# A change to a kernel

A Trainium2 kernel in Tile. Each change is traced through the code before it is run; then its result is given, and at the end why.

## The inputs

From the reference program:

~~~python
D_MODEL = 1024
BATCH = 1
SEQ = 512
DEPTH = 1
N_MEM = 256
GRID_W = 64
HY_W = 512
NA_HEADS = 8
NA_HEAD_DIM = 64
NA_W = NA_HEADS * NA_HEAD_DIM
NA_WIN_ROWS = 8
NA_WIN_COLS = 16
SC_W = 512
XA_HEADS = 4
XA_HEAD_DIM = D_MODEL // XA_HEADS
D_FF = 2816
HY_ORDER = 2
HY_EMB = 33
HY_HIDDEN = 64
HY_FAST_DECAY = 0.3
HY_SLOW_DECAY = 1.5
HY_TARGET = 1e-2
N_BRANCH = 3
EPS = 1e-6
PROJ_W = 3 * HY_W + 3 * NA_W + 3 * SC_W + N_BRANCH * D_MODEL
kernel_name = "hybrid_hyena_natten_shortconv_encoder"
_drawn_inputs = setup_inputs
def setup_inputs(seed: int = 0) -> dict:
    key = jax.random.key(seed)
    ks = jax.random.split(key, 24)
    def nrm(k, shape, scale):
        return jax.random.normal(k, shape, jnp.float32) * scale
    return {
        "x": nrm(ks[0], (BATCH, SEQ, D_MODEL), 1.0),
        "mem": nrm(ks[1], (BATCH, N_MEM, D_MODEL), 1.0),
        "norm_gains": 1.0 + nrm(ks[2], (DEPTH, 6, D_MODEL), 0.05),
        "mem_norm": 1.0 + nrm(ks[3], (DEPTH, D_MODEL), 0.05),
        "w_in": nrm(ks[4], (DEPTH, D_MODEL, PROJ_W), D_MODEL ** -0.5),
        "gate_bias": nrm(ks[5], (DEPTH, N_BRANCH, D_MODEL), 0.02),
        "hy_short_w": nrm(ks[6], (DEPTH, 3, 3 * HY_W), 3 ** -0.5),
        "hy_w1": nrm(ks[7], (DEPTH, HY_EMB, HY_HIDDEN), HY_EMB ** -0.5),
        "hy_b1": nrm(ks[8], (DEPTH, HY_HIDDEN), 0.02),
        "hy_w2": nrm(ks[9], (DEPTH, HY_HIDDEN, HY_HIDDEN), HY_HIDDEN ** -0.5),
        "hy_b2": nrm(ks[10], (DEPTH, HY_HIDDEN), 0.02),
        "hy_w3": nrm(ks[11], (DEPTH, HY_HIDDEN, 2 * HY_ORDER * HY_W), 0.05 * HY_HIDDEN ** -0.5),
        "hy_freq": 1.0 + nrm(ks[12], (DEPTH, 2, HY_HIDDEN), 0.05),
        "hy_bias": nrm(ks[13], (DEPTH, HY_ORDER, HY_W), 0.1),
        "na_rpb": nrm(ks[14], (DEPTH, NA_HEADS, 2 * NA_WIN_ROWS - 1, 2 * NA_WIN_COLS - 1), 0.02),
        "sc_conv_w": nrm(ks[15], (DEPTH, 3, SC_W), 3 ** -0.5),
        "w_branch": nrm(ks[16], (DEPTH, N_BRANCH, HY_W, D_MODEL), HY_W ** -0.5),
        "w_out": nrm(ks[17], (DEPTH, D_MODEL, D_MODEL), D_MODEL ** -0.5),
        "xa_wq": nrm(ks[18], (DEPTH, D_MODEL, D_MODEL), D_MODEL ** -0.5),
        "xa_wkv": nrm(ks[19], (DEPTH, D_MODEL, 2 * D_MODEL), D_MODEL ** -0.5),
        "xa_wo": nrm(ks[20], (DEPTH, D_MODEL, D_MODEL), D_MODEL ** -0.5),
        "ffn_up": nrm(ks[21], (DEPTH, D_MODEL, 2 * D_FF), D_MODEL ** -0.5),
        "ffn_conv": nrm(ks[22], (DEPTH, 3, 2 * D_FF), 3 ** -0.5),
        "ffn_down": nrm(ks[23], (DEPTH, D_FF, D_MODEL), D_FF ** -0.5),
    }
def setup_inputs(seed=0):
    import zlib
    import numpy as np
    out = dict(_drawn_inputs(seed))
    spreads = {}
    factors = {'gate_bias': 8.0, 'hy_b1': 8.0, 'hy_b2': 8.0, 'hy_freq': 8.0, 'na_rpb': 26.761}
    for name, (base, spread) in spreads.items():
        noise = np.random.default_rng([zlib.crc32(name.encode()), seed]).standard_normal(out[name].shape)
        drawn = base * np.exp(spread * noise) if base else spread * noise
        out[name] = __import__('jax').numpy.asarray(drawn.astype(out[name].dtype))
    for name, factor in factors.items():
        out[name] = (out[name] * factor).astype(out[name].dtype)
    return out
~~~

## The kernel

This version passes the check below. Parts that the changes do not touch are left out, as marked.

~~~python
from contextlib import ExitStack
import concourse.bass as bass
from concourse import mybir
F32 = mybir.dt.float32
F32R = mybir.dt.float32r
ACT = mybir.ActivationFunctionType
ALU = mybir.AluOpType
AX = mybir.AxisListType
PSUM = bass.MemoryType.PSUM
P = 128
L = 512
D = 1024
M = 256
KD = D // P
CH = 512
FF = 2816
KF = FF // P
EPS = 1e-6
PI = 3.1415925
G0, G2, G4, GM = 0, 8, 16, 24
GB = 32
HYW = GB + 24
SCW = HYW + 36
FFW = SCW + 12
NCOL = FFW + 132
def f(ap):
    return ap.bitcast(F32)
def rev(ap):
    pat = [list(q) for q in ap.ap]
    step, n = pat[-1]
    pat[-1] = [-step, n]
    return bass.AP(ap.tensor, ap.offset + (n - 1) * step, pat)
def shaped(ap, offset, *dims):
    return bass.AP(ap.tensor, ap.offset + offset, [list(ap.ap[0])] + [list(q) for q in dims])
class Trunk:
    def __init__(self, ctx, tc, d, dump=None):
        self.ctx, self.tc, self.nc, self.d = ctx, tc, tc.nc, d
        self.dump = dump or (lambda *a: None)
        self.blocks, self.share = 0, 0
        self.base = ctx.enter_context(tc.tile_pool(name="base", bufs=1))
        self.dram = ctx.enter_context(tc.tile_pool(name="scratch", bufs=1, space=bass.MemoryType.DRAM))
        self.psum = ctx.enter_context(tc.tile_pool(name="psum", bufs=1, space=PSUM))
    def pool(self, name, **kw):
        return self.tc.tile_pool(name=name, bufs=1, reuse_waits="tile", **kw)
    def mm_bank(self):
        return self.psum.tile([P, 512], F32, tag="mm", bufs=4, name="mm")
    def aux_bank(self):
        return self.psum.tile([P, 512], F32, tag="aux", bufs=4, name="aux")
    def tmp(self, tag, shape=(P, 512), bufs=2, dtype=F32):
        return self.base.tile(list(shape), dtype, tag=tag, bufs=bufs, name=tag)
    def high(self, out, in_, scale=1.0):
        self.nc.scalar.activation(out=out, in_=in_, func=ACT.Copy, bias=0.0, scale=scale)
    def low(self, out, in_, high, eng=None):
        (eng or self.nc.vector).tensor_tensor(out=out, in0=in_, in1=f(high), op=ALU.subtract)
    def split(self, out_h, out_l, in_):
        self.high(out_h, in_)
        self.low(out_l, in_, out_h)
    def mm3(self, out, a, b, first, last):
        (ah, al), (bh, bl) = a, b
        mm = self.nc.tensor.matmul
        mm(out, ah, bh, start=first, stop=False)
        mm(out, ah, bl, start=False, stop=False)
        mm(out, al, bh, start=False, stop=last)
    def block(self, src):
        b = self.base
        raw = b.tile([P, 1024], F32, tag="wr", bufs=3, name="wr")
        self.nc.sync.dma_start(out=raw[:], in_=src)
        h = b.tile([P, 1024], F32R, tag="wh", bufs=4, name="wh")
        lo = b.tile([P, 1024], F32R, tag="wl", bufs=4, name="wl")
        self.high(h[:], raw[:])
        self.low(lo[:], raw[:], h[:], self.nc.gpsimd if self.turn() else None)
        return h, lo
    def turn(self):
        self.blocks += 1
        return self.share and self.blocks % self.share == 0
    def colvec(self, c):
        return self.cols[:, c : c + 1]
    def constants(self):
        nc, b, d = self.nc, self.base, self.d
        self.cols = b.tile([P, NCOL], F32, name="cols")
        nc.sync.dma_start(out=self.cols[:], in_=d["cols"])
        self.ident = b.tile([P, P], F32, name="ident")
        nc.sync.dma_start(out=self.ident[:], in_=d["ident"])
        self.ones = b.tile([P, P], F32, name="ones")
        nc.vector.memset(self.ones[:], 1.0)
        self.half = b.tile([P, 4], F32, name="half")
        nc.vector.memset(self.half[:], -0.5)
    def rstd(self, ssq, n, eng=None):
        nc = self.nc
        r = self.tmp("rstd", (P, 4), bufs=4)
        (eng or nc.gpsimd).tensor_scalar(out=r[:, :n], in0=ssq, scalar1=1.0 / D, scalar2=EPS, op0=ALU.mult, op1=ALU.add)
        q = self.tmp("rstq", (P, 4), bufs=4)
        nc.gpsimd.tensor_tensor(out=q[:, :n], in0=r[:, :n], in1=self.half[:, :n], op=ALU.pow)
        return q
    def norm_columns(self, pool, src, n, gcol, name, keep):
        nc = self.nc
        nt = n // P
        raws, tot = [], None
        for k in range(KD):
            raw = pool.tile([P, n], F32, tag="nc_raw", bufs=KD, name="nc_raw")
            nc.sync.dma_start(out=raw[:], in_=src[:, k, :])
            sq = pool.tile([P, n], F32, tag="nc_sq", bufs=4, name="nc_sq")
            nc.scalar.activation(out=sq[:], in_=raw[:], func=ACT.Square)
            raws.append(raw)
            if k:
                nc.vector.tensor_tensor(out=sq[:], in0=sq[:], in1=tot[:], op=ALU.add)
            tot = sq
        ps = self.aux_bank()
        for j in range(nt):
            nc.tensor.matmul(ps[:, j : j + 1], tot[:, j * P : (j + 1) * P], self.ones[:, 0:1], start=j == 0, stop=j == nt - 1)
        r = self.rstd(ps[:, :nt], nt, nc.vector)
        bc = self.aux_bank()
        dg = pool.tile([P, nt, P], F32, name="diag")
        nc.vector.tensor_tensor(out=dg[:], in0=shaped(self.ident[:], 0, [0, nt], [1, P]), in1=shaped(r[:], 0, [1, nt], [0, P]),
                                op=ALU.mult)
        nc.tensor.matmul(bc[:, :n], self.ones[:], dg[:].rearrange("p a b -> p (a b)"), start=True, stop=True)
        hs, ls = [], []
        for k in range(KD):
            t = pool.tile([P, n], F32, tag="nc_sq", bufs=4, name="nc_t")
            nc.vector.scalar_tensor_tensor(
                out=t[:], in0=raws[k][:], scalar=self.colvec(gcol + k), in1=bc[:, :n], op0=ALU.mult, op1=ALU.mult
            )
            h = keep.tile([P, n], F32R, tag=name + "h", bufs=KD, name=name + "h")
            lo = keep.tile([P, n], F32R, tag=name + "l", bufs=KD, name=name + "l")
            self.split(h[:], lo[:], t[:])
            hs.append(h)
            ls.append(lo)
        return hs, ls
    def project(self, src, x, n=L):
        h, lo = self.block(src)
        ps = self.mm_bank()
        for k in range(KD):
            c = slice(k * P, (k + 1) * P)
            self.mm3(ps[:, :n], (h[:, c], lo[:, c]), (x[0][k][:], x[1][k][:]), k == 0, k == KD - 1)
        return ps
    def conv3(self, out, ps, col):
        nc = self.nc
        w0, w1, w2 = col
        nc.scalar.activation(out=out, in_=ps, func=ACT.Copy, bias=0.0, scale=self.colvec(w1))
        nc.vector.scalar_tensor_tensor(
            out=out[:, 1:L], in0=ps[:, 0 : L - 1], scalar=self.colvec(w0), in1=out[:, 1:L], op0=ALU.mult, op1=ALU.add
        )
        nc.vector.scalar_tensor_tensor(
            out=out[:, 0 : L - 1], in0=ps[:, 1:L], scalar=self.colvec(w2), in1=out[:, 0 : L - 1], op0=ALU.mult, op1=ALU.add
        )
    def sine(self, pool, ps, rows, bcol, fcol, name):
        nc, v = self.nc, self.nc.vector
        a, t, n = (pool.tile([rows, L], F32, tag="sin" + s, bufs=1, name=name) for s in "atn")
# ... lines 149 to 159 left out
    def filter_net(self, pool, keep):
        nc, d = self.nc, self.d
        sm = pool.tile([P, 4], F32, name="hysmall")
        nc.sync.dma_start(out=sm[:], in_=d["hy_small"])
        self.small = sm
        z = pool.tile([33, L], F32, name="z")
        nc.sync.dma_start(out=z[:], in_=d["z"])
        w1 = pool.tile([33, 64], F32, name="w1")
        nc.sync.dma_start(out=w1[:], in_=d["hy_w1"])
        w2 = pool.tile([64, P], F32, name="w2")
        nc.sync.dma_start(out=w2[:], in_=d["hy_w2"])
        ps = self.aux_bank()
        nc.tensor.matmul(ps[:64, :], w1[:], z[:], start=True, stop=True)
        h1 = self.sine(pool, ps[:64, :], 64, 0, 1, "sa")
        ps = self.aux_bank()
        nc.tensor.matmul(ps[:], w2[:], h1[:], start=True, stop=True)
        h2 = self.sine(pool, ps[:], P, 2, 3, "sb")
        hs = keep.tile([P, L], F32R, name="h2s")
# ... lines 178 to 180 left out
    def filters(self, pool, hs):
        nc, d = self.nc, self.d
        mats = {}
        for n in ("cos", "sin"):
            raw = pool.tile([P, 1024], F32, tag="fraw", bufs=1, name="fraw")
            nc.sync.dma_start(out=raw[:], in_=d["hy_" + n])
            h, lo = (pool.tile([P, 4, 256], F32R, name=n + s) for s in "hl")
            self.split(h[:], lo[:], raw[:].rearrange("p (a b) -> p a b", a=4))
            mats[n] = (h, lo)
        self.kd = self.dram.tile([2, 4, P, 2, 2, 256], F32, name="kd")
        for o in range(2):
            raw = pool.tile([P, 1024], F32, tag="fraw", bufs=1, name="fraw")
            nc.sync.dma_start(out=raw[:], in_=d["hy_w3"][o])
            bias = pool.tile([1, CH], F32, tag="od", bufs=2, name="hybias")
            nc.sync.dma_start(out=bias[:], in_=d["hy_bias"][:, o, :])
            w3a = pool.tile([P, 1024], F32R, name="w3a")
            w3b = pool.tile([P, 1024], F32R, name="w3b")
# ... lines 198 to 202 left out
            for t in range(4):
                dec = pool.tile([P, CH], F32, tag="dec", bufs=2, name="dec")
                nc.sync.dma_start(out=dec[:], in_=d["decay"][:, t, :])
                part = []
                for way in range(2):
# ... lines 208 to 212 left out
                    e = pool.tile([P, CH], F32, tag="hfb%d" % way, bufs=2, name="hfb")
# ... lines 214 to 217 left out
                for n, op in (("a", ALU.add), ("b", ALU.subtract)):
                    s = pool.tile([P, CH], F32, tag="ab" + n, bufs=1, name="ab" + n)
# ... lines 220 to 222 left out
                    h = pool.tile([P, CH], F32R, tag="h" + n, bufs=4, name="h" + n)
                    lo = pool.tile([P, CH], F32R, tag="l" + n, bufs=4, name="l" + n)
                    self.split(h[:], lo[:], s[:])
                    ab[n, t] = (h[:], lo[:])
            for ft in range(2):
                kt = [pool.tile([P, 2, 2, 256], F32, tag="kt", bufs=2, name="kt") for _ in range(2)]
                for ri, (n, m) in enumerate((("a", "cos"), ("b", "sin"))):
# ... lines 230 to 237 left out
                    od = pool.tile([P, CH], F32, tag="od", bufs=2, name="od")
# ... lines 239 to 250 left out
    def hyena_consts(self, pool):
        nc, d = self.nc, self.d
        self.phi = {}
        for n in ("fp", "fm", "ip", "im"):
            raw = self.base.tile([P, 1024], F32, tag="wr", bufs=3, name="wr")
            nc.sync.dma_start(out=raw[:], in_=d["hy_" + n])
            h, lo = (pool.tile([P, 1024], F32R, name=n + s) for s in "hl")
            self.split(h[:], lo[:], raw[:])
            self.phi[n] = (h, lo)
    def hyena_project(self, pool, c, x):
        got = []
        for part in range(3):
            for i in range(2):
                blk = part * 4 + 2 * c + i
                ps = self.project(self.d["w_in"][blk], x)
                t = pool.tile([P, L], F32, tag="vx%d" % part, bufs=4, name="vx%d" % part)
                self.conv3(t[:], ps[:], [HYW + tap * 12 + blk for tap in range(3)])
                got.append(t)
        return got[0:2], got[2:4], got[4:6]
    def long_conv(self, pool, c, o, v, gate):
        nc = self.nc
        sh = pool.tile([P, 4, 256], F32R, tag="sh", bufs=1, name="sh")
        sl = pool.tile([P, 4, 256], F32R, tag="sl", bufs=1, name="sl")
        for i in range(2):
            s = pool.tile([P, 2, 256], F32, tag="sfold", bufs=2, name="sfold")
# ... lines 276 to 285 left out
        for ft in range(4):
            k = pool.tile([P, 2, 256], F32, tag="kst", bufs=5, name="kst")
# ... lines 288 to 299 left out
            a, b = (pool.tile([P, 2, 256], F32, tag="cm" + s, bufs=2, name="cm" + s) for s in "ab")
            nc.vector.tensor_tensor(out=a[:], in0=pm3, in1=k[:], op=ALU.mult)
            nc.vector.tensor_tensor(out=b[:], in0=pm3, in1=shaped(k[:], 256, [-256, 2], [1, 256]), op=ALU.mult)
            y = pool.tile([P, 2, 256], F32, tag="cy", bufs=2, name="cy")
            nc.gpsimd.tensor_tensor(out=y[:, 0, :], in0=a[:, 0, :], in1=a[:, 1, :], op=ALU.subtract)
            nc.vector.tensor_tensor(out=y[:, 1, :], in0=b[:, 0, :], in1=b[:, 1, :], op=ALU.add)
            h = pool.tile([P, 2, 256], F32R, tag="yh", bufs=4, name="yh")
            lo = pool.tile([P, 2, 256], F32R, tag="yl", bufs=4, name="yl")
# ... lines 308 to 310 left out
        for i in range(2):
# ... lines 312 to 321 left out
            ws = pool.tile([P, 256], F32, tag="ws", bufs=2, name="ws")
            self.high(ws[:], uw[:, 256:512])
            y = pool.tile([P, 512], F32, tag="yc", bufs=2, name="yc")
# ... lines 325 to 327 left out
    def short_conv(self, pool, x):
        nc = self.nc
        out = []
        for i in range(4):
            pc = self.project(self.d["w_in"][28 + i], x)
            cg = pool.tile([P, L], F32, tag="scc", bufs=1, name="scc")
            self.high(cg[:], pc[:])
            px = self.project(self.d["w_in"][32 + i], x)
            cx = pool.tile([P, L], F32, tag="scx", bufs=1, name="scx")
            nc.vector.tensor_tensor(out=cx[:], in0=px[:], in1=cg[:], op=ALU.mult)
            t = pool.tile([P, L], F32, tag="sct", bufs=1, name="sct")
            self.conv3(t[:], cx[:], [SCW + tap * 4 + i for tap in range(3)])
            pb = self.project(self.d["w_in"][24 + i], x)
            y = pool.tile([P, L], F32, tag="yc", bufs=4, name="yc")
# ... lines 342 to 344 left out
    BASES = (0, 8, 24, 32)
    def values(self, pool, x):
        nc = self.nc
        banks = [self.mm_bank() for _ in range(4)]
        for kp in range(4):
# ... lines 350 to 356 left out
        vd = self.dram.tile([8, 64, CH], F32, name="vd")
        for j in range(4):
            t = pool.tile([P, CH], F32, tag="npt", bufs=2, name="vraw")
# ... lines 360 to 362 left out
        for b in range(4):
            for j in range(2):
                t = pool.tile([P, CH], F32, tag="v", bufs=8, name="v")
# ... lines 366 to 368 left out
    def natten(self, pool, yp, x):
        nc, d = self.nc, self.d
        mask = pool.tile([P, 3, 32], F32, name="mask")
# ... lines 372 to 374 left out
        for hp in range(4):
            pq = self.project(d["w_in"][12 + hp], x)
            qs = []
            for e in range(2):
                own, oth = slice(64 * e, 64 * e + 64), slice(64 - 64 * e, 128 - 64 * e)
                qa = pool.tile([P, L], F32R, tag="qa", bufs=4, name="qa")
# ... lines 381 to 387 left out
            for e in range(2):
                own, oth = slice(64 * e, 64 * e + 64), slice(64 - 64 * e, 128 - 64 * e)
                ka = pool.tile([P, L], F32R, tag="ka", bufs=4, name="ka")
                kb = pool.tile([P, L], F32R, tag="kb", bufs=4, name="kb")
# ... lines 392 to 399 left out
            for e in range(2):
                h = 2 * hp + e
                g = pool.tile([P, 8, 48], F32, tag="rpb", bufs=2, name="rpb")
# ... lines 403 to 405 left out
                for i, x0 in enumerate((16, 8, 0)):
                    t = pool.tile([P, 8, 32], F32, tag="gm%d" % i, bufs=2, name="gm")
# ... lines 408 to 411 left out
                for bp in range(2):
# ... lines 413 to 419 left out
                    s = pool.tile([P, 2, 256], F32, tag="nas", bufs=2, name="nas")
# ... lines 421 to 431 left out
                    pt = pool.tile([P, 512], F32, tag="npt", bufs=2, name="npt")
# ... lines 433 to 441 left out
            hi, lo = (yp.tile([P, L], F32R, tag="yb" + q, bufs=4, name="yb" + q) for q in "hl")
# ... lines 443 to 447 left out
        return out
    def softmax(self, pool, out, s, scale):
        nc = self.nc
        nm, sm, rs = (self.tmp("smx" + q, (P, 2), bufs=4) for q in "msr")
        nc.vector.tensor_reduce(out=nm[:], in_=s[:], axis=AX.X, op=ALU.max, negate=True)
        if scale != 1.0:
            nc.vector.tensor_scalar(out=nm[:], in0=nm[:], scalar1=scale, scalar2=None, op0=ALU.mult)
        for i in range(2):
            nc.scalar.activation(out=out[:, i, :], in_=s[:, i, :], func=ACT.Exp, bias=nm[:, i : i + 1], scale=scale,
                                 accum_out=sm[:, i : i + 1])
        nc.vector.reciprocal(out=rs[:], in_=sm[:])
        for i in range(2):
            nc.vector.tensor_scalar(out=out[:, i, :], in0=out[:, i, :], scalar1=rs[:, i : i + 1], scalar2=1.0,
                                    op0=ALU.mult, op1=ALU.mult)
    def split_tiles(self, pool, name, ys):
        out = []
        for y in ys:
            h, lo = (pool.tile([P, L], F32R, tag=name + q, bufs=4, name=name + q) for q in "hl")
            self.split(h[:], lo[:], y[:])
            out.append((h[:], lo[:]))
        return out
    def gate(self, pool, b, dt, x, tag, bufs):
        ps = self.project(self.d["w_in"][36 + 8 * b + dt], x)
        g = pool.tile([P, L], F32, tag=tag, bufs=bufs, name=tag)
        self.nc.scalar.activation(out=g[:], in_=ps[:], func=ACT.Sigmoid, bias=self.colvec(GB + 8 * b + dt), scale=1.0)
        return g
    def branch(self, w, i, y):
        ps = self.mm_bank()
        for k in range(4):
            c = slice(i * 512 + k * P, i * 512 + (k + 1) * P)
            self.mm3(ps[:], (w[0][:, c], w[1][:, c]), y[k], k == 0, k == 3)
        return ps
    def merge_first(self, pool, dp, x, ya, yc):
# ... lines 481 to 486 left out
        gc = [self.gate(pool, 2, 2 * dp + i, x, "gtmp", 2) for i in range(2)]
        w = self.block(self.d["w_branch"][dp, 2])
        for i in range(2):
            ps = self.branch(w, i, yc)
            nc.vector.tensor_tensor(out=gc[i][:], in0=ps[:], in1=gc[i][:], op=ALU.mult)
            nc.gpsimd.tensor_tensor(out=gs[i][:], in0=gs[i][:], in1=gc[i][:], op=ALU.add)
        gb = [self.gate(pool, 1, 2 * dp + i, x, "gmid", 4) for i in range(2)]
        return gs, gb
    def merge_last(self, mp, dp, first, yb):
        nc = self.nc
        gs, gb = first
        out = []
        w = self.block(self.d["w_branch"][dp, 1])
        for i in range(2):
            ps = self.branch(w, i, yb)
            nc.vector.tensor_tensor(out=gb[i][:], in0=ps[:], in1=gb[i][:], op=ALU.mult)
            nc.vector.tensor_tensor(out=gs[i][:], in0=gs[i][:], in1=gb[i][:], op=ALU.add)
            h, lo = (mp.tile([P, L], F32R, tag="m" + q, bufs=KD, name="m" + q) for q in "hl")
            self.split(h[:], lo[:], gs[i][:])
            out.append((h, lo))
        return out
    def token_product(self, wres, src, lhs, after):
        w = {}
        for kp in range(4):
            w[0, kp] = self.block(src[0, kp])
        for kp in range(4):
            raw = self.base.tile([P, 1024], F32, tag="wr", bufs=3, name="wr")
            self.nc.sync.dma_start(out=raw[:], in_=src[1, kp])
            h, lo = (wres.tile([P, 1024], F32R, tag="wres" + q, bufs=4, name="wres") for q in "hl")
            self.split(h[:], lo[:], raw[:])
            w[1, kp] = (h, lo)
        for j in range(4):
            js = slice(j * P, (j + 1) * P)
            banks = []
            for n in range(2):
                ps = self.mm_bank()
                for k in range(KD):
                    c = slice((k % 2) * 512, (k % 2 + 1) * 512)
                    self.mm3(ps[:], tuple(q[:, js] for q in lhs[k]), tuple(q[:, c] for q in w[n, k // 2]), k == 0, k == KD - 1)
                banks.append(ps)
            after(j, banks)
    def gain(self, i):
        g = self.res.tile([P, D], F32, tag="gb", bufs=2, name="gb")
        self.nc.sync.dma_start(out=g[:], in_=self.d["gains"][i].partition_broadcast(P))
        return g
    def square_sum(self, acc, in_, junk):
        self.nc.scalar.activation(out=junk, in_=in_, func=ACT.Square, accum_out=acc)
    def post_norm(self, j, banks, gain):
        nc = self.nc
        acc = self.tmp("ssqp", (P, 2), bufs=4)
        t = self.res.tile([P, D], F32, tag="nt", bufs=2, name="nt")
        for n in range(2):
            self.square_sum(acc[:, n : n + 1], banks[n][:], t[:, n * 512 : (n + 1) * 512])
        tot = self.tmp("ssqt", (P, 1), bufs=4)
        nc.gpsimd.tensor_tensor(out=tot[:], in0=acc[:, 0:1], in1=acc[:, 1:2], op=ALU.add)
        r = self.rstd(tot[:], 1)
        for n in range(2):
            c = slice(n * 512, (n + 1) * 512)
            nc.vector.scalar_tensor_tensor(out=t[:, c], in0=banks[n][:], scalar=r[:, 0:1], in1=gain[:, c],
                                           op0=ALU.mult, op1=ALU.mult)
        nc.vector.tensor_tensor(out=self.xr[j][:], in0=self.xr[j][:], in1=t[:], op=ALU.add)
    def pre_norm(self, j, gain, ht):
        nc = self.nc
        x = self.xr[j]
        acc = self.tmp("ssqx", (P, 1), bufs=4)
        t = self.res.tile([P, D], F32, tag="nt", bufs=2, name="nt")
        self.square_sum(acc[:], x[:], t[:])
        r = self.rstd(acc[:], 1)
        nc.vector.scalar_tensor_tensor(out=t[:], in0=x[:], scalar=r[:, 0:1], in1=gain[:], op0=ALU.mult, op1=ALU.mult)
        js = slice((j % 2) * P, (j % 2 + 1) * P)
        h, lo = ht[j // 2]
        for q in range(2):
            tr = self.aux_bank()
            for k in range(4):
                c = q * 512 + k * P
                nc.tensor.transpose(tr[:, k * P : (k + 1) * P], t[:, c : c + P], self.ident[:])
            t3 = tr[:].rearrange("p (a b) -> p a b", a=4)
            self.split(h[:, 4 * q : 4 * q + 4, js], lo[:, 4 * q : 4 * q + 4, js], t3)
    def halves(self, pool, name):
        return [tuple(pool.tile([P, KD, 256], F32R, name=name + q + str(i)) for q in "hl") for i in range(2)]
    def project_half(self, ps, w, ht, i):
        for k in range(KD):
            c = slice(k * P, (k + 1) * P)
            self.mm3(ps[:, i * 256 : (i + 1) * 256], tuple(q[:, c] for q in w), tuple(q[:, k, :] for q in ht[i]),
                     i == 0 and k == 0, i == 1 and k == KD - 1)
    def memory(self, kv, mem):
        nc, d = self.nc, self.d
        km = []
        for kt in range(KD):
            ps = self.project(d["xa_wk"][kt], mem, M)
            h, lo = (kv.tile([P, M], F32R, tag="km" + q, bufs=KD, name="km") for q in "hl")
            self.split(h[:], lo[:], ps[:, :M])
            km.append((h[:], lo[:]))
        vm = [tuple(kv.tile([P, D], F32R, name="vm%d%s" % (j, q)) for q in "hl") for j in range(2)]
        for n in range(2):
            banks = [self.mm_bank() for _ in range(2)]
            for kp in range(4):
                h, lo = self.block(d["xa_wv"][n, kp])
                for kk in range(2):
                    k = 2 * kp + kk
                    c = slice(kk * 512, (kk + 1) * 512)
                    for j in range(2):
                        js = slice(j * P, (j + 1) * P)
                        self.mm3(banks[j][:], (mem[0][k][:, js], mem[1][k][:, js]), (h[:, c], lo[:, c]), k == 0, k == KD - 1)
            for j in range(2):
                c = slice(n * 512, (n + 1) * 512)
                self.split(vm[j][0][:, c], vm[j][1][:, c], banks[j][:])
        return km, vm
    def queries(self, pool, ht):
        q = []
        for kt in range(KD):
            w = self.block(self.d["xa_wq"][kt])
            ps = self.mm_bank()
            for i in range(2):
                self.project_half(ps, w, ht, i)
            h, lo = (pool.tile([P, L], F32R, tag="xq" + s, bufs=KD, name="xq") for s in "hl")
            self.split(h[:], lo[:], ps[:])
            q.append((h, lo))
        return q
    def attend(self, pool, op, q, km, vm):
        nc = self.nc
        out = []
        for h in range(4):
            pts = [self.aux_bank() for _ in range(2)]
            for tp in range(2):
                ps = self.aux_bank()
                for i in range(2):
                    js = slice((2 * tp + i) * P, (2 * tp + i + 1) * P)
                    for kk in range(2):
                        kt = 2 * h + kk
                        self.mm3(ps[:, i * 256 : (i + 1) * 256], tuple(s[:, js] for s in q[kt]), km[kt],
                                 i == 0 and kk == 0, i == 1 and kk == 1)
                s = pool.tile([P, 2, 256], F32, tag="xas", bufs=2, name="xas")
                self.softmax(pool, s, ps[:].rearrange("p (a b) -> p a b", a=2), 0.0625)
                for i in range(2):
                    js = slice((2 * tp + i) * P, (2 * tp + i + 1) * P)
                    for j in range(2):
                        nc.tensor.matmul(pts[j][:, js], s[:, i, j * P : (j + 1) * P], self.ident[:], is_transpose=True,
                                         start=tp == 0 and i == 0, stop=tp == 1 and i == 1)
            pt = []
            for j in range(2):
                hi, lo = (op.tile([P, L], F32R, tag="pt" + s, bufs=4, name="pt") for s in "hl")
                self.split(hi[:], lo[:], pts[j][:])
                pt.append((hi[:], lo[:]))
            for v in range(2):
                c = slice(h * 256 + v * P, h * 256 + (v + 1) * P)
                ps = self.mm_bank()
                for j in range(2):
                    self.mm3(ps[:], tuple(s[:, c] for s in vm[j]), pt[j], j == 0, j == 1)
                hi, lo = (op.tile([P, L], F32R, tag="o" + s, bufs=KD, name="o") for s in "hl")
                self.split(hi[:], lo[:], ps[:])
                out.append((hi, lo))
        return out
    AHEAD = 4
    def mlp_up(self, tp, ap, ht):
        nc, d = self.nc, self.d
        order = [i + KF * s for i in range(KF) for s in range(2)]
        pend = []
        for c in order[: self.AHEAD]:
            w = self.block(d["ffn_up"][c])
            ps = self.mm_bank()
            self.project_half(ps, w, ht, 0)
            pend.append((w, ps))
        act = []
        for n, c in enumerate(order):
            if n < self.AHEAD:
                w, ps = pend[n]
            else:
                w = self.block(d["ffn_up"][c])
                ps = self.mm_bank()
                self.project_half(ps, w, ht, 0)
            self.project_half(ps, w, ht, 1)
            val = n % 2
            u = tp.tile([P, L], F32, tag="u%d" % val, bufs=2, name="u")
            self.conv3(u[:], ps[:], [FFW + tap * 44 + c for tap in range(3)])
            if not val:
                nc.scalar.activation(out=u[:], in_=u[:], func=ACT.Gelu_apprx_tanh)
                g = u
            else:
                nc.vector.tensor_tensor(out=u[:], in0=u[:], in1=g[:], op=ALU.mult)
                h, lo = (ap.tile([P, L], F32R, tag="act" + q, bufs=KF, name="act") for q in "hl")
                self.split(h[:], lo[:], u[:])
                act.append((h, lo))
        return act
    LATE = 6
    def mlp_down(self, yp, act):
        nc, d = self.nc, self.d
        gain = self.gain(5)
        acc = [self.tmp("ssqp", (P, 2), bufs=4) for _ in range(4)]
        ys = [yp.tile([P, 512], F32, tag="y0", bufs=4, name="y0") for _ in range(4)]
        for n in range(2):
            banks = [self.mm_bank() for _ in range(4)]
            ws = []
            def one(j, k):
                c = slice((k % 2) * 512, (k % 2 + 1) * 512)
                js = slice(j * P, (j + 1) * P)
                self.mm3(banks[j][:], tuple(q[:, js] for q in act[k]), tuple(q[:, c] for q in ws[k // 2]), k == 0, k == KF - 1)
            late = self.LATE if n else 0
            for kp in range(KF // 2):
                ws.append(self.block(d["ffn_down"][n, kp]))
                for k in (2 * kp, 2 * kp + 1):
                    if k < KF - late:
                        for j in range(4):
                            one(j, k)
            for j in range(4):
                for k in range(KF - late, KF):
                    one(j, k)
                t = yp.tile([P, 512], F32, tag="y1", bufs=3, name="y1")
                self.square_sum(acc[j][:, n : n + 1], banks[j][:], t[:])
                if not n:
                    nc.vector.tensor_tensor(out=ys[j][:], in0=banks[j][:], in1=gain[:, 0:512], op=ALU.mult)
                    continue
                tot = self.tmp("ssqt", (P, 1), bufs=4)
                nc.gpsimd.tensor_tensor(out=tot[:], in0=acc[j][:, 0:1], in1=acc[j][:, 1:2], op=ALU.add)
                r = self.rstd(tot[:], 1)
                x = self.xr[j]
                rows = slice(j * P, (j + 1) * P)
                nc.vector.scalar_tensor_tensor(out=x[:, 0:512], in0=ys[j][:], scalar=r[:, 0:1], in1=x[:, 0:512],
                                               op0=ALU.mult, op1=ALU.add)
                nc.sync.dma_start(out=d["out"][rows, 0:512], in_=x[:, 0:512])
                nc.vector.scalar_tensor_tensor(out=t[:], in0=banks[j][:], scalar=r[:, 0:1], in1=gain[:, 512:D],
                                               op0=ALU.mult, op1=ALU.mult)
                nc.vector.tensor_tensor(out=x[:, 512:D], in0=x[:, 512:D], in1=t[:], op=ALU.add)
                nc.sync.dma_start(out=d["out"][rows, 512:D], in_=x[:, 512:D])
    def go(self):
        tc, nc, d = self.tc, self.nc, self.d
        right, left = ExitStack(), ExitStack()
        def on_right(name):
            return right.enter_context(self.pool(name, side="right"))
        def on_left(name):
            return left.enter_context(self.pool(name))
        hp = on_right("ht")
        sc = on_left("short")
        hy = on_left("hyena")
        with self.pool("net") as pm:
            hs = self.filter_net(pm, hp)
            self.constants()
# ... lines 724 to 739 left out
        yc = self.split_tiles(yp, "yc", yc)
        left.close()
        gp = on_right("gates")
        with self.pool("natten") as na:
            yb = self.natten(na, yp, x)
        mp = on_left("merged")
        first, merged = [], []
        for step in range(6):
            if step >= 2:
                merged += self.merge_last(mp, step - 2, first[step - 2], yb)
            if step < 4:
                first.append(self.merge_first(gp, step, x, ya, yc))
        right.close()
        self.res = on_right("residual")
        self.xr = []
        for j in range(4):
            t = self.res.tile([P, D], F32, tag="xr", bufs=4, name="xr")
            nc.sync.dma_start(out=t[:], in_=d["x"][j * P : (j + 1) * P, :])
            self.xr.append(t)
        inner = ExitStack()
        h2 = self.halves(inner.enter_context(self.pool("h2", side="right")), "h2")
        mpool = inner.enter_context(self.pool("memn", side="right"))
        g1, g2 = self.gain(1), self.gain(2)
        def after_merge(j, banks):
            self.post_norm(j, banks, g1)
            self.pre_norm(j, g2, h2)
        with self.pool("memnorm") as mn:
            mem = self.norm_columns(mn, d["memt"], M, GM, "mn", mpool)
        with self.pool("wres") as wres:
            self.token_product(wres, d["w_out"], merged, after_merge)
        left.close()
        for j in range(4):
            self.dump("x1%d" % j, self.xr[j])
        kv = on_left("kv")
        km, vm = self.memory(kv, mem)
        qp = on_left("queries")
        q = self.queries(qp, h2)
        inner.close()
        op = inner.enter_context(self.pool("attended", side="right"))
        o = self.attend(qp, op, q, km, vm)
        left.close()
        h3 = self.halves(on_left("h3"), "h3")
        g3, g4 = self.gain(3), self.gain(4)
        def after_attention(j, banks):
            self.post_norm(j, banks, g3)
            self.pre_norm(j, g4, h3)
        with self.pool("wres2") as wres:
            self.token_product(wres, d["xa_wo"], o, after_attention)
        inner.close()
        for j in range(4):
            self.dump("x2%d" % j, self.xr[j])
        ap = on_right("act")
        with self.pool("up", side="right") as tp:
            act = self.mlp_up(tp, ap, h3)
        left.close()
        with self.pool("down") as yp:
            self.mlp_down(yp, act)
        right.close()
def host(a):
    import math
    import numpy as np
    f32 = np.float32
    c = np.ascontiguousarray
    def fcols(w):
        k, n = w.shape
        return c(w.reshape(k // P, P, n // P, P).transpose(2, 1, 0, 3).reshape(n // P, P, k))
    def trows(w):
        k, n = w.shape
        return c(w.reshape(k // 256, 2, P, n // 512, 512).transpose(3, 0, 2, 1, 4).reshape(n // 512, k // 256, P, 1024))
    def vec(v):
        return v.reshape(-1, P).T
# ... lines 811 to 815 left out
    ins["w_branch"] = c(br.reshape(4, 3, P, 1024))
    ins["w_out"] = trows(a["w_out"][0])
    ins["xa_wq"] = fcols(a["xa_wq"][0])
    ins["xa_wk"] = fcols(a["xa_wkv"][0][:, :D])
# ... lines 820 to 849 left out
    kk = np.arange(0, 512, 2)
# ... lines 851 to 863 left out
    at = np.arange(32)[None, :]
    mask = []
    for b, base in ((0, 0), (1, 8), (3, 32)):
        first = np.clip(16 * b + back - 8, 0, 48) - base
        mask.append(np.where((at >= first) & (at < first + 16), 0.0, -1e30).astype(f32))
    ins["na_mask"] = c(np.tile(np.stack(mask, axis=1), (8, 1, 1)))
    ins["ident"] = np.eye(P, dtype=f32)
    return ins
def kernel(**inputs):
# ... lines 873 to 878 left out
    d = {n: nc.dram_tensor("in_" + n, v.shape, F32, kind="ExternalInput").ap() for n, v in arrays.items()}
    d["out"] = nc.dram_tensor("out", (L, D), F32, kind="ExternalOutput").ap()
# ... lines 881 to 885 left out
~~~

## The check

Each version is built for the chip and then run in the instruction-level simulator with its race detector on. The run must end, and the outputs must be finite and agree with the reference within bounds. A version can fail by a data race, a semaphore race, a deadlock, NaN or inf, wrong values, a read of memory that it has not written, or a refusal by the build. The simulator fills memory that was never written with NaN and refuses most reads of bytes that still belong to an earlier tile. Tile gives a tile its slot at its first write; tiles of one tag take their slots in the order in which the code first writes them, while other ready work may be reordered; a deadlock over slots is found when the kernel is built. The race detector takes semaphore waits and drains, with what follows from them, as order. Queue order serves between TensorE's matmuls and transposes, except in the row-tile case below; on another engine it does not order a compute instruction's write after an earlier compute instruction's read, whatever the distance. It also counts as data races, when nothing orders them, two engines on one PSUM bank and 32-partition quadrant, reads included; two matmuls from different row tiles of one tiling mode into one bank and quadrant; and two Pool instructions in which different Q7 cores both read or both write the same 16 partitions, the cores being counted from each operand's start partition. A wait on an engine's compute instruction covers its earlier compute instructions. Most reads of SBUF or PSUM bytes last written under another tensor's name are refused, padding included.

## Change 1, to the kernel above

~~~diff
--- before.py
+++ after.py
@@ -85,6 +85,8 @@
         nc.vector.memset(self.ones[:], 1.0)
         self.half = b.tile([P, 4], F32, name="half")
         nc.vector.memset(self.half[:], -0.5)
+        self.eps = b.tile([P, 1], F32, name="eps")
+        nc.vector.memset(self.eps[:], EPS)
     def rstd(self, ssq, n, eng=None):
         nc = self.nc
         r = self.tmp("rstd", (P, 4), bufs=4)
@@ -505,8 +507,9 @@
             self.split(h[:], lo[:], gs[i][:])
             out.append((h, lo))
         return out
-    def token_product(self, wres, src, lhs, after):
+    def token_product(self, wres, src, lhs, gain, gain2, ht):
         w = {}
+        late = None
         for kp in range(4):
             w[0, kp] = self.block(src[0, kp])
         for kp in range(4):
@@ -524,42 +527,57 @@
                     c = slice((k % 2) * 512, (k % 2 + 1) * 512)
                     self.mm3(ps[:], tuple(q[:, js] for q in lhs[k]), tuple(q[:, c] for q in w[n, k // 2]), k == 0, k == KD - 1)
                 banks.append(ps)
-            after(j, banks)
+            if late is not None:
+                self.turn_tile(j - 1, late, ht)
+            self.post_norm(j, banks, gain)
+            late = self.pre_norm(j, gain2)
+        return lambda: self.turn_tile(3, late, ht)
     def gain(self, i):
         g = self.res.tile([P, D], F32, tag="gb", bufs=2, name="gb")
         self.nc.sync.dma_start(out=g[:], in_=self.d["gains"][i].partition_broadcast(P))
         return g
     def square_sum(self, acc, in_, junk):
         self.nc.scalar.activation(out=junk, in_=in_, func=ACT.Square, accum_out=acc)
+    def rstd_sqrt(self, ssq, rest=None):
+        nc = self.nc
+        bias = self.eps[:, 0:1]
+        if rest is not None:
+            e = self.tmp("rste", (P, 1), bufs=4)
+            nc.vector.tensor_scalar(out=e[:], in0=rest, scalar1=1.0 / D, scalar2=EPS, op0=ALU.mult, op1=ALU.add)
+            bias = e[:]
+        q = self.tmp("rstr", (P, 1), bufs=4)
+        nc.scalar.activation(out=q[:], in_=ssq, func=ACT.Sqrt, bias=bias, scale=1.0 / D)
+        r = self.tmp("rstq", (P, 4), bufs=4)
+        nc.vector.reciprocal(out=r[:, 0:1], in_=q[:])
+        return r
     def post_norm(self, j, banks, gain):
         nc = self.nc
         acc = self.tmp("ssqp", (P, 2), bufs=4)
         t = self.res.tile([P, D], F32, tag="nt", bufs=2, name="nt")
         for n in range(2):
             self.square_sum(acc[:, n : n + 1], banks[n][:], t[:, n * 512 : (n + 1) * 512])
-        tot = self.tmp("ssqt", (P, 1), bufs=4)
-        nc.gpsimd.tensor_tensor(out=tot[:], in0=acc[:, 0:1], in1=acc[:, 1:2], op=ALU.add)
-        r = self.rstd(tot[:], 1)
+        r = self.rstd_sqrt(acc[:, 1:2], acc[:, 0:1])
         for n in range(2):
             c = slice(n * 512, (n + 1) * 512)
             nc.vector.scalar_tensor_tensor(out=t[:, c], in0=banks[n][:], scalar=r[:, 0:1], in1=gain[:, c],
                                            op0=ALU.mult, op1=ALU.mult)
         nc.vector.tensor_tensor(out=self.xr[j][:], in0=self.xr[j][:], in1=t[:], op=ALU.add)
-    def pre_norm(self, j, gain, ht):
-        nc = self.nc
+    def pre_norm(self, j, gain):
         x = self.xr[j]
         acc = self.tmp("ssqx", (P, 1), bufs=4)
         t = self.res.tile([P, D], F32, tag="nt", bufs=2, name="nt")
         self.square_sum(acc[:], x[:], t[:])
-        r = self.rstd(acc[:], 1)
-        nc.vector.scalar_tensor_tensor(out=t[:], in0=x[:], scalar=r[:, 0:1], in1=gain[:], op0=ALU.mult, op1=ALU.mult)
+        r = self.rstd_sqrt(acc[:])
+        self.nc.vector.scalar_tensor_tensor(out=t[:], in0=x[:], scalar=r[:, 0:1], in1=gain[:], op0=ALU.mult, op1=ALU.mult)
+        return t
+    def turn_tile(self, j, t, ht):
         js = slice((j % 2) * P, (j % 2 + 1) * P)
         h, lo = ht[j // 2]
         for q in range(2):
             tr = self.aux_bank()
             for k in range(4):
                 c = q * 512 + k * P
-                nc.tensor.transpose(tr[:, k * P : (k + 1) * P], t[:, c : c + P], self.ident[:])
+                self.nc.tensor.transpose(tr[:, k * P : (k + 1) * P], t[:, c : c + P], self.ident[:])
             t3 = tr[:].rearrange("p (a b) -> p a b", a=4)
             self.split(h[:, 4 * q : 4 * q + 4, js], lo[:, 4 * q : 4 * q + 4, js], t3)
     def halves(self, pool, name):
@@ -569,76 +587,72 @@
             c = slice(k * P, (k + 1) * P)
             self.mm3(ps[:, i * 256 : (i + 1) * 256], tuple(q[:, c] for q in w), tuple(q[:, k, :] for q in ht[i]),
                      i == 0 and k == 0, i == 1 and k == KD - 1)
-    def memory(self, kv, mem):
-        nc, d = self.nc, self.d
+    def keys(self, kv, mem, tiles):
         km = []
-        for kt in range(KD):
-            ps = self.project(d["xa_wk"][kt], mem, M)
+        for kt in tiles:
+            ps = self.project(self.d["xa_wk"][kt], mem, M)
             h, lo = (kv.tile([P, M], F32R, tag="km" + q, bufs=KD, name="km") for q in "hl")
             self.split(h[:], lo[:], ps[:, :M])
             km.append((h[:], lo[:]))
-        vm = [tuple(kv.tile([P, D], F32R, name="vm%d%s" % (j, q)) for q in "hl") for j in range(2)]
-        for n in range(2):
-            banks = [self.mm_bank() for _ in range(2)]
-            for kp in range(4):
-                h, lo = self.block(d["xa_wv"][n, kp])
+        return km
+    def memory_values(self, vm, mem, n):
+        banks = [self.mm_bank() for _ in range(2)]
+        for kp in range(4):
+            h, lo = self.block(self.d["xa_wv"][n, kp])
+            for kk in range(2):
+                k = 2 * kp + kk
+                c = slice(kk * 512, (kk + 1) * 512)
+                for j in range(2):
+                    js = slice(j * P, (j + 1) * P)
+                    self.mm3(banks[j][:], (mem[0][k][:, js], mem[1][k][:, js]), (h[:, c], lo[:, c]), k == 0, k == KD - 1)
+        c = slice(n * 512, (n + 1) * 512)
+        for j in range(2):
+            self.split(vm[j][0][:, c], vm[j][1][:, c], banks[j][:])
+    def query(self, pool, ht, kt):
+        w = self.block(self.d["xa_wq"][kt])
+        ps = self.mm_bank()
+        for i in range(2):
+            self.project_half(ps, w, ht, i)
+        h, lo = (pool.tile([P, L], F32R, tag="xq" + s, bufs=KD, name="xq") for s in "hl")
+        self.split(h[:], lo[:], ps[:])
+        return h, lo
+    def scores(self, pool, h, q, km):
+        out = []
+        for tp in range(2):
+            ps = self.aux_bank()
+            for i in range(2):
+                js = slice((2 * tp + i) * P, (2 * tp + i + 1) * P)
                 for kk in range(2):
-                    k = 2 * kp + kk
-                    c = slice(kk * 512, (kk + 1) * 512)
-                    for j in range(2):
-                        js = slice(j * P, (j + 1) * P)
-                        self.mm3(banks[j][:], (mem[0][k][:, js], mem[1][k][:, js]), (h[:, c], lo[:, c]), k == 0, k == KD - 1)
+                    kt = 2 * h + kk
+                    self.mm3(ps[:, i * 256 : (i + 1) * 256], tuple(s[:, js] for s in q[kt]), km[kt],
+                             i == 0 and kk == 0, i == 1 and kk == 1)
+            s = pool.tile([P, 2, 256], F32, tag="xas", bufs=4, name="xas")
+            self.softmax(pool, s, ps[:].rearrange("p (a b) -> p a b", a=2), 0.0625)
+            out.append(s)
+        return out
+    def turn_scores(self, pool, ss):
+        pt = []
+        for j in range(2):
+            tr = self.aux_bank()
+            for i in range(4):
+                self.nc.tensor.transpose(tr[:, i * P : (i + 1) * P], ss[i // 2][:, i % 2, j * P : (j + 1) * P], self.ident[:])
+            hi, lo = (pool.tile([P, L], F32R, tag="pt" + s, bufs=4, name="pt") for s in "hl")
+            self.split(hi[:], lo[:], tr[:])
+            pt.append((hi[:], lo[:]))
+        return pt
+    def attended(self, pool, h, pt, vm):
+        out = []
+        for v in range(2):
+            c = slice(h * 256 + v * P, h * 256 + (v + 1) * P)
+            ps = self.mm_bank()
             for j in range(2):
-                c = slice(n * 512, (n + 1) * 512)
-                self.split(vm[j][0][:, c], vm[j][1][:, c], banks[j][:])
-        return km, vm
-    def queries(self, pool, ht):
-        q = []
-        for kt in range(KD):
-            w = self.block(self.d["xa_wq"][kt])
-            ps = self.mm_bank()
-            for i in range(2):
-                self.project_half(ps, w, ht, i)
-            h, lo = (pool.tile([P, L], F32R, tag="xq" + s, bufs=KD, name="xq") for s in "hl")
-            self.split(h[:], lo[:], ps[:])
-            q.append((h, lo))
-        return q
-    def attend(self, pool, op, q, km, vm):
-        nc = self.nc
-        out = []
-        for h in range(4):
-            pts = [self.aux_bank() for _ in range(2)]
-            for tp in range(2):
-                ps = self.aux_bank()
-                for i in range(2):
-                    js = slice((2 * tp + i) * P, (2 * tp + i + 1) * P)
-                    for kk in range(2):
-                        kt = 2 * h + kk
-                        self.mm3(ps[:, i * 256 : (i + 1) * 256], tuple(s[:, js] for s in q[kt]), km[kt],
-                                 i == 0 and kk == 0, i == 1 and kk == 1)
-                s = pool.tile([P, 2, 256], F32, tag="xas", bufs=2, name="xas")
-                self.softmax(pool, s, ps[:].rearrange("p (a b) -> p a b", a=2), 0.0625)
-                for i in range(2):
-                    js = slice((2 * tp + i) * P, (2 * tp + i + 1) * P)
-                    for j in range(2):
-                        nc.tensor.matmul(pts[j][:, js], s[:, i, j * P : (j + 1) * P], self.ident[:], is_transpose=True,
-                                         start=tp == 0 and i == 0, stop=tp == 1 and i == 1)
-            pt = []
-            for j in range(2):
-                hi, lo = (op.tile([P, L], F32R, tag="pt" + s, bufs=4, name="pt") for s in "hl")
-                self.split(hi[:], lo[:], pts[j][:])
-                pt.append((hi[:], lo[:]))
-            for v in range(2):
-                c = slice(h * 256 + v * P, h * 256 + (v + 1) * P)
-                ps = self.mm_bank()
-                for j in range(2):
-                    self.mm3(ps[:], tuple(s[:, c] for s in vm[j]), pt[j], j == 0, j == 1)
-                hi, lo = (op.tile([P, L], F32R, tag="o" + s, bufs=KD, name="o") for s in "hl")
-                self.split(hi[:], lo[:], ps[:])
-                out.append((hi, lo))
+                self.mm3(ps[:], tuple(s[:, c] for s in vm[j]), pt[j], j == 0, j == 1)
+            hi, lo = (pool.tile([P, L], F32R, tag="o" + s, bufs=KD, name="o") for s in "hl")
+            self.split(hi[:], lo[:], ps[:])
+            out.append((hi, lo))
         return out
     AHEAD = 4
-    def mlp_up(self, tp, ap, ht):
+    def mlp_up(self, tp, ap, ht, last):
         nc, d = self.nc, self.d
         order = [i + KF * s for i in range(KF) for s in range(2)]
         pend = []
@@ -647,6 +661,7 @@
             ps = self.mm_bank()
             self.project_half(ps, w, ht, 0)
             pend.append((w, ps))
+        last()
         act = []
         for n, c in enumerate(order):
             if n < self.AHEAD:
@@ -696,9 +711,7 @@
                 if not n:
                     nc.vector.tensor_tensor(out=ys[j][:], in0=banks[j][:], in1=gain[:, 0:512], op=ALU.mult)
                     continue
-                tot = self.tmp("ssqt", (P, 1), bufs=4)
-                nc.gpsimd.tensor_tensor(out=tot[:], in0=acc[j][:, 0:1], in1=acc[j][:, 1:2], op=ALU.add)
-                r = self.rstd(tot[:], 1)
+                r = self.rstd_sqrt(acc[j][:, 1:2], acc[j][:, 0:1])
                 x = self.xr[j]
                 rows = slice(j * P, (j + 1) * P)
                 nc.vector.scalar_tensor_tensor(out=x[:, 0:512], in0=ys[j][:], scalar=r[:, 0:1], in1=x[:, 0:512],
@@ -760,37 +773,41 @@
         h2 = self.halves(inner.enter_context(self.pool("h2", side="right")), "h2")
         mpool = inner.enter_context(self.pool("memn", side="right"))
         g1, g2 = self.gain(1), self.gain(2)
-        def after_merge(j, banks):
-            self.post_norm(j, banks, g1)
-            self.pre_norm(j, g2, h2)
+        with self.pool("wres") as wres:
+            last = self.token_product(wres, d["w_out"], merged, g1, g2, h2)
+        left.close()
         with self.pool("memnorm") as mn:
             mem = self.norm_columns(mn, d["memt"], M, GM, "mn", mpool)
-        with self.pool("wres") as wres:
-            self.token_product(wres, d["w_out"], merged, after_merge)
-        left.close()
+        kv = on_left("kv")
+        km = self.keys(kv, mem, range(4))
+        last()
+        km += self.keys(kv, mem, range(4, 8))
+        vm = [tuple(kv.tile([P, D], F32R, name="vm%d%s" % (j, q)) for q in "hl") for j in range(2)]
+        self.memory_values(vm, mem, 0)
         for j in range(4):
             self.dump("x1%d" % j, self.xr[j])
-        kv = on_left("kv")
-        km, vm = self.memory(kv, mem)
         qp = on_left("queries")
-        q = self.queries(qp, h2)
+        q, ss, pt, o = [], [], [], []
+        for h in range(4):
+            q += [self.query(qp, h2, 2 * h + i) for i in range(2)]
+            ss.append(self.scores(qp, h, q, km))
+        self.memory_values(vm, mem, 1)
         inner.close()
         op = inner.enter_context(self.pool("attended", side="right"))
-        o = self.attend(qp, op, q, km, vm)
+        for h in range(4):
+            pt = self.turn_scores(op, ss[h])
+            o += self.attended(op, h, pt, vm)
         left.close()
         h3 = self.halves(on_left("h3"), "h3")
         g3, g4 = self.gain(3), self.gain(4)
-        def after_attention(j, banks):
-            self.post_norm(j, banks, g3)
-            self.pre_norm(j, g4, h3)
         with self.pool("wres2") as wres:
-            self.token_product(wres, d["xa_wo"], o, after_attention)
+            last = self.token_product(wres, d["xa_wo"], o, g3, g4, h3)
         inner.close()
         for j in range(4):
             self.dump("x2%d" % j, self.xr[j])
         ap = on_right("act")
         with self.pool("up", side="right") as tp:
-            act = self.mlp_up(tp, ap, h3)
+            act = self.mlp_up(tp, ap, h3, last)
         left.close()
         with self.pool("down") as yp:
             self.mlp_down(yp, act)
~~~

### Trace

1. The diff in order.
 - `constants`: new base tile `eps`, [P,1], filled by a vector memset.
 - `token_product`: takes gains and `ht`, calls `turn_tile(j - 1, late, ht)` before `post_norm(j)`, and returns a closure for tile 3.
 - `rstd_sqrt`: new tags `rste` and `rstr`, reuses `rstq`; ScalarE Sqrt followed by VectorE reciprocal.
 - `post_norm`, `pre_norm`, `mlp_down`: use `rstd_sqrt`; `pre_norm` returns its `nt` tile; `turn_tile` does the transposes through aux banks.
 - `memory` becomes `keys` and `memory_values`; `queries` becomes `query`.
 - `attend` becomes `scores` (tag `xas`, bufs 2 to 4), `turn_scores` (aux banks, tag `pt`) and `attended` (tag `o`).
 - `mlp_up`: calls `last()` after the first four half projections.
 - `go`: `memnorm` opens after `wres` closes, the keys are split around `last()`, all four heads are scored first, then `memory_values(…, 1)`, then the heads are turned.

2. `eps` and `rstd_sqrt`. `self.eps` is written by `nc.vector.memset(self.eps[:], EPS)` in `constants`, long before `token_product`. The Sqrt takes `acc` in SBUF and a [P,1] SBUF bias. In `post_norm`, bias = acc0/D + EPS and scale·in = acc1/D, so the Sqrt argument is (acc0+acc1)/D + EPS, the old argument. The reciprocal writes `r[:, 0:1]`, and only that column is read. Sqrt and reciprocal replace pow(-0.5); the Trainium skill's ScalarE page measures Sqrt at 58 ULP at most over [1,2), which is small beside any ordinary tolerance. Both operands are legal.

3. Tag `nt`, bufs 2, with `late` held longer. j=0: post_norm takes slot 0, pre_norm slot 1 (`late`). j=1: `turn_tile(0, late)` is written first and reads slot 1; post_norm(1) takes slot 0, whose earlier readers ended with the `xr` add; pre_norm(1) takes slot 1 after the transposes. j=3 is alike, leaving slot 1 live for the closure. Does any `nt` allocation come before `last()`? Between the first product and `last()` stand only `norm_columns` and four `keys`, and neither uses `nt`. Between the second product and its `last()` stand four `project_half` calls. The tag closes.

4. Closure targets. The first `last()` writes `h2[1]`, columns 128 to 255, before any `query` reads `h2`, and before `inner.close()`. The second writes `h3[1]`. The four early `project_half(ps, w, ht, 0)` read `h3[0]` only, written by `turn_tile(0)` and `turn_tile(1)`; `project_half(..., 1)` comes after `last()`. The h3 pool on the left closes after `mlp_up`. The pending mm banks are separate banks from the aux banks of the transposes, so their open groups are undisturbed. It closes.

5. Pools. `mem` lives in `mpool` inside `inner`, which closes after `memory_values(vm, mem, 1)`. `vm` is half written by n=0 and half by n=1; `attended` for heads 2 and 3 reads columns 512 and up, after n=1 in code. `ss` tiles lie in `qp`, still open during `turn_scores`. Lifetimes close.

6. Space at the query phase, in bytes. Base: wr 12288, wh 16384, wl 16384, cols about 960, ident and ones 1024, small tiles about 1200, near 48250. kv: km 16384 and vm 16384. qp: xq 32768 and xas 8192. Right: residual 32768, h2 32768, memn 16384. The sum is about 203,900 against about 208 KiB usable (the Trainium skill's SBUF page). The printed tiles fit with about 9 KB over; the left-out lines are not counted.

7. The attention loop, `xas` slots. Each `scores` call writes two tiles: `pool.tile([P, 2, 256], F32, tag="xas", bufs=4, name="xas")`, one per `tp`. By heads:
 - h=0: X1, X2 take slots 0, 1.
 - h=1: X3, X4 take slots 2, 3.
 - h=2: X5, X6 need slots 0, 1.
 - h=3: X7, X8 need slots 2, 3.

 The first write of X5 is the Exp in `softmax`, `out=out[:, i, :]`. It needs X1 released. Who reads X1 last? `turn_scores(op, ss[0])`, through `ss[i // 2][:, i % 2, ...]`, which is written after the whole `for h` scoring loop. `ss` keeps all eight tiles, and the tag has four slots.

8. Question: can the scheduler run the transposes of head 0 earlier, as ready work, and so free X1? They write `tr = self.aux_bank()`, tag `aux`, bufs 4, and tiles of a tag are first written in code order. Number the aux tiles from the attention phase:
 - h=0: A0, A1; h=1: A2, A3.
 - h=2: A4, A5; h=3: A6, A7.
 - `turn_scores(op, ss[0])`: A8 for j=0, A9 for j=1.

 A0 to A3 are released once the softmaxes of heads 0 and 1 have read them, since X1 to X4 have slots. A4 to A7 may then be written by score matmuls. A4 is released only when both Exps of X5 have read it, A5 with X6, A6 with X7, A7 with X8. All four of those Exps stand behind a slot of X1 to X4. So A4 to A7 keep all four aux banks.

 A8 needs one of those banks and cannot go before them. X1 is released only after both A8 and A9 have taken its transposes. The circle is X5 → X1's release → A8/A9 → an aux bank → A4's release → Exp into X5.

9. Does anything else break the circle? `memory_values(vm, mem, 1)` uses only mm banks and `block` tiles, and releases neither `xas` nor `aux`. The earlier `turn_tile` aux tiles are read by splits that do not depend on `xas`. The old `attend` turned each tile within the same `tp` trip, so two buffers were enough; the new code separates write from read across four heads with only four. No reordering of ready work helps, because aux bank order and `xas` order both bind.

10. Remaining places. `turn_scores` places tile tp=i//2, row half i%2, at columns i·128, the old `js`. `attended` keeps the order of `o`, 2h+v. The `pt` tag has four slots, two used per head and read by `attended` of that head. `mlp_down` only changes its rstd. No further fault is seen.

11. Weighing. The arithmetic, the deferred turn and the space close on the printed lines. The `xas` circle holds on every schedule: eight live score tiles in four slots, with the turning transposes also kept from the aux banks. The slot allocation at build time should find it, before any simulation of values. The forecast is a deadlock at head 2's first softmax.

Verdict before the run: it deadlocks (chance of passing: 3 in 100).

### Result

The version deadlocked.

~~~text
DeadlockException: Deadlock detected!
Tile gb_9477 (needed by I-9478, InstDMACopy from kernel.py::537) is waiting for a slot of tag 'gb' (without tag= or offset=, a tile's tag is its name) of pool 'residual' (bufs=2); all of that tag's slots are held by gb_6341, gb_6343.
Tile xas_5888 (needed by I-5894, InstActivation from kernel.py::458) is waiting for a slot of tag 'xas' (without tag= or offset=, a tile's tag is its name) of pool 'queries' (bufs=4); all of that tag's slots are held by xas_5556, xas_5580, xas_5722, xas_5746.
Tile aux_6172 (needed by I-6173, InstMatmult from kernel.py::638) is waiting for a slot of tag 'aux' (without tag= or offset=, a tile's tag is its name) of pool 'psum' (bufs=4); all of that tag's slots are held by aux_5875, aux_5899, aux_6041, aux_6065.
Tile wr_6390 (needed by I-6391, InstDMACopy from kernel.py::517) is waiting for a slot of tag 'wr' (without tag= or offset=, a tile's tag is its name) of pool 'base' (bufs=3); all of that tag's slots are held by wr_6372, wr_6378, wr_6384.
If the tiles on a line above must be live at the same time, raise bufs= for their tag or give some of them another tag.
  line 898, in kernel: with _tile.TileContext(nc) as tc, ExitStack() as ctx:
~~~

## Trying a fix

Steps 7 and 8 found this fault. Tile xas_5888 is X5, waiting on four held slots; aux_6172 is A8, waiting on aux_5875, aux_5899, aux_6041 and aux_6065, which are A4 to A7. The gb and wr lines follow downstream. Scoring every head first needs eight xas slots.

~~~diff
--- before.py
+++ after.py
@@ -627,5 +627,5 @@
                     self.mm3(ps[:, i * 256 : (i + 1) * 256], tuple(s[:, js] for s in q[kt]), km[kt],
                              i == 0 and kk == 0, i == 1 and kk == 1)
-            s = pool.tile([P, 2, 256], F32, tag="xas", bufs=4, name="xas")
+            s = pool.tile([P, 2, 256], F32, tag="xas", bufs=8, name="xas")
             self.softmax(pool, s, ps[:].rearrange("p (a b) -> p a b", a=2), 0.0625)
             out.append(s)
~~~

Eight slots let all eight Exps run before any turn, so A4 to A7 are released and A8 gets a bank. The risk is space: four slots add 8192 bytes, giving about 212,096 of about 212,800 at the query phase. The same total comes from h3, residual, act and u tiles in mlp_up, so no higher peak is likely. A fault hidden behind the deadlock remains possible; passing is likely. Chance of passing: 86 in 100.

The patched version passed the check.

The pass confirms that the slot circle was the build's obstacle and that the larger tag fits. It was not run on a chip. The patch cures the fault, adds no order and keeps all heads scored first; it gives up 8192 bytes per partition. Scoring and turning head by head, as the old `attend` did, would also avoid the circle; in this kernel the turned tiles go to `op`, which opens after `inner.close()`, and its `pt` slots alone, at `bufs=4`, take 16384 bytes, which do not fit beside `h2` and `memn`. The forecast's "all eight Exps" is false: eight tiles take sixteen Exps.

## Why change 1 failed

A slot returns only after its holder's last read or write, and tiles of one tag are first written in code order. A reader that needs a slot of a second tag is therefore stuck when fillers that wait for the slots it would free hold all of that tag's slots. The check states the order of first writes, and the message shows the slots of `xas` and `aux` still held by tiles that have readers to come. The old `attend` was safe with two buffers because each score tile's transposes were written in the `tp` trip that filled it, so to get their banks they never had to wait for a later score tile.

On a chip. The build stops while the instructions are being ordered, so no program exists and nothing reaches a chip.

The trace in hindsight. Steps 7 and 8 decided it, and the message bears out both. Step 8 miscounts in "All four of those Exps", since X5 to X8 take two Exps each, eight in all; its argument is unchanged. Step 6 left the omitted lines uncounted. With the four added slots its sum becomes about 212,100 of about 212,800 bytes, and the patched version still built, so the query phase fits. That version's pass also agrees with the conclusions of steps 2 to 5 on numbers and lifetimes, which the deadlock had kept from being run.

To carry over. When a change splits a loop into one that fills tiles and a later one that reads them, count the tiles live between the two against `bufs`. Then check whether the readers need slots of a second tag, here the PSUM tag `aux`, that the blocked fillers already hold.
